# A change to a kernel

A Trainium2 kernel in raw Bass. Each change is traced through the code before it is run; then its result is given, and at the end why.

## The inputs

From the reference program:

~~~python
D_MODEL = 1024
BATCH = 1
SEQ = 256
DEPTH = 4
N_MIXERS = 3
N_A_LAYERS = (DEPTH + 2) // 3
N_B_LAYERS = (DEPTH + 1) // 3
N_C_LAYERS = DEPTH // 3
RMS_EPS = 1e-6
A_EXPAND = 128
A_HEADS = D_MODEL // A_EXPAND
A_HEAD_V = D_MODEL // A_HEADS
A_CHUNK = 64
B_HEAD_DIM = 128
B_HEADS = D_MODEL // B_HEAD_DIM
B_BLOCK = 256
B_TOPK = 3
B_QUERY_BLOCK = 128
REL_BUCKETS = 32
REL_MAX_DISTANCE = 1024
C_WINDOWS = (2, 4, 8, 16)
C_GROUPS = len(C_WINDOWS)
C_GROUP_DIM = D_MODEL // C_GROUPS
D_FF = 4 * D_MODEL
kernel_name = "hybrid_hgrn2_moba_pool_decoder"
_drawn_inputs = setup_inputs
def setup_inputs(seed: int = 0) -> dict:
    key = jax.random.key(seed)
    ks = jax.random.split(key, 16)
    def nrm(k, shape, fan_in):
        return jax.random.normal(k, shape, jnp.float32) * (fan_in ** -0.5)
    def gain(k, shape, s=0.05):
        return 1.0 + s * jax.random.normal(k, shape, jnp.float32)
    return {
        'x': jax.random.normal(ks[0], (BATCH, SEQ, D_MODEL), jnp.float32),
        'norm_mix': gain(ks[1], (DEPTH, D_MODEL)),
        'norm_mlp': gain(ks[2], (DEPTH, D_MODEL)),
        'norm_final': gain(ks[3], (D_MODEL,)),
        'a_w_in': nrm(ks[4], (N_A_LAYERS, D_MODEL, 4 * D_MODEL), D_MODEL),
        'a_lower_bound': jax.random.normal(ks[5], (N_A_LAYERS, A_HEADS * A_EXPAND), jnp.float32),
        'a_head_norm': gain(ks[6], (N_A_LAYERS, A_HEAD_V)),
        'a_w_out': nrm(ks[7], (N_A_LAYERS, D_MODEL, D_MODEL), D_MODEL),
        'b_w_qkv': nrm(ks[8], (N_B_LAYERS, D_MODEL, 3 * D_MODEL), D_MODEL),
        'b_w_out': nrm(ks[9], (N_B_LAYERS, D_MODEL, D_MODEL), D_MODEL),
        'rel_bias': 0.3 * jax.random.normal(ks[10], (REL_BUCKETS, B_HEADS), jnp.float32),
        'c_w_group': nrm(ks[11], (N_C_LAYERS, C_GROUPS, C_GROUP_DIM, C_GROUP_DIM), C_GROUP_DIM),
        'c_scale': gain(ks[12], (N_C_LAYERS, D_MODEL), 0.1),
        'mlp_w1': nrm(ks[13], (DEPTH, D_MODEL, D_FF), D_MODEL),
        'mlp_w2': nrm(ks[14], (DEPTH, D_FF, D_MODEL), D_FF),
    }
def setup_inputs(seed=0):
    import zlib
    import numpy as np
    out = dict(_drawn_inputs(seed))
    spreads = {}
    factors = {'a_lower_bound': 3.053}
    for name, (base, spread) in spreads.items():
        noise = np.random.default_rng([zlib.crc32(name.encode()), seed]).standard_normal(out[name].shape)
        drawn = base * np.exp(spread * noise) if base else spread * noise
        out[name] = __import__('jax').numpy.asarray(drawn.astype(out[name].dtype))
    for name, factor in factors.items():
        out[name] = (out[name] * factor).astype(out[name].dtype)
    return out
~~~

## The kernel

This version passes the check below. Parts that the changes do not touch are left out, as marked.

~~~python
from contextlib import ExitStack
import numpy as np
import concourse.bass as bass
from concourse import mybir
P = 128
ALU = mybir.AluOpType
ACT = mybir.ActivationFunctionType
AX = mybir.AxisListType
F32 = mybir.dt.float32
F32R = mybir.dt.float32r
U8 = mybir.dt.uint8
SEQ, D, DFF, DEPTH, HEADS, BUCKETS = 256, 1024, 4096, 4, 8, 32
# ... lines 13 to 55 left out
    def did(self, ins, sem=None, value=None):
        key = "own" if sem is None else sem.name
        self.counts[key] = self.counts.get(key, 0) + 1 if value is None else value
        ins.then_inc(self.own if sem is None else sem, 1)
        self.last = (self.own if sem is None else sem, self.counts[key])
# ... lines 61 to 63 left out
def build_decoder(nc, x, norm_mix, norm_mlp, norm_final, a_w_in, a_lower_bound, a_head_norm, a_w_out,
# ... lines 65 to 96 left out
    with ctx:
# ... lines 98 to 108 left out
        arena = sb("arena", [P, 12800])
# ... lines 110 to 117 left out
        masks = sb("masks", [P, 10, P], U8)
# ... lines 119 to 147 left out
        cmb = carve(11776, 4, P)
# ... lines 149 to 191 left out
        acc = [ctx.enter_context(nc.psum_tensor(f"acc{i}", [P, 512], F32)) for i in range(4)]
# ... lines 193 to 209 left out
        act_chain, dve_chain, pool_chain = sem("act_chain"), sem("dve_chain"), sem("pool_chain")
# ... lines 211 to 218 left out
        p_done, k_done, k_sb, g_mm, g_read, cross_sb = ([sem("p_done0"), sem("p_done1")], sem("k_done"), sem("k_sb"), sem("g_mm"), sem("g_read"),
# ... lines 220 to 281 left out
        def wait_level_taken(eng, j, level):
            quad, at = divmod(level, 8)
            if at == 7:
                eng.wait_ge(cross_sb, 2 * j + quad + 1)
            else:
                eng.wait_ge(g_read, 14 * j + 7 * quad + at + 1)
# ... lines 288 to 365 left out
        def _(pe):
# ... lines 367 to 612 left out
                    mm = pe.matmul(o[:, P:SEQ], vt[1], weights[:, h, SEQ:SEQ + P], start=False, stop=True)
                mm.then_inc(o_mm, 1)
            for layer in range(DEPTH):
                n = mix_norm(layer)
                g0, b0 = first_group[f"in{layer}"], first_bank[f"in{layer}"]
                need = lambda kt, n=n: need_x(n, kt)
                j = layer // 3
                if layer % 3 == 0:
                    free = mixer_banks(layer, 2)
                    def acc_read(k):
                        pe.wait_ge(y_sb, 4 * (layer - 1) + k + 1)
                    def first_norm(quarters=[0]):
                        quarters[0] += 1
                        if quarters[0] == 1:
                            token_column(0)
                        if quarters[0] == 2:
                            other_gains()
                    if layer == 0:
                        first_group_products(g0, need)
                        ones_mm(0)
                        group("T", g0 + 1, 2, free, need, first_norm)
                    else:
                        group("T", g0, 0, acc_read, need, norm_steps(n), acc[0:2], early=True, half_used=unit_free)
                        group("T", g0 + 1, 2, free, need)
                    def level_product(level):
                        if level >= 2:
                            wait_level_taken(pe, j, level - 2)
                        elif level == 0 and layer == 0:
                            pe.wait_ge(gains_sb, 2)
                        gb = acc[2 + level % 2]
                        pe.wait_ge(p_done[level // 8], 8 * j + level % 8 + 1)
                        quad, lev = divmod(level, 8)
                        if lev == 7:
                            pe.wait_ge(k_done, 14 * j + 7 * quad + 7)
                        else:
                            pe.wait_ge(k_sb, 14 * j + 7 * quad + lev + 1)
                        for h in range(4):
                            at = 1024 * quad + h * P
                            if lev == 7:
                                pk, pq = kq[:, quad, 0, h, :], qf[:, quad, 1, h, :]
                            else:
                                pk = pick[lev % 2][:, h * P:(h + 1) * P]
                                pq = halves(flat_qf, at, LEVELS[lev], True, P)
                            mm = pe.matmul(gb[:, h * P:(h + 1) * P], pk, pq, start=True, stop=True)
                        mm.then_inc(g_mm, 1)
                    def diagonal_products(quad):
                        pe.wait_ge(fk_done, 4 * j + 2 * (quad + 1))
                        pe.wait_ge(silu_done, 8 * j + 2 * (quad + 1))
                        for tile in range(TT):
                            gb = acc[tile] if quad else misc[tile]
                            for h in range(4):
                                mm = pe.matmul(gb[:, h * P:(h + 1) * P], kq[:, quad, tile, h, :], qq[:, quad, tile, h, :],
                                               start=True, stop=True)
                            mm.then_inc(diag_mm, 1)
                    def quad_outputs(quad):
                        pe.wait_ge(part_done, 2 * j + quad + 1)
                        pe.wait_ge(diag_read, 4 * j + 2 * quad + 2)
                        pe.wait_ge(cross_sb, 2 * j + quad + 1)
                        pe.wait_ge(bank_free, free_count(layer) + 8 + 4 * quad)
                        for tile in range(TT):
                            for i in range(4):
                                h = 4 * quad + i
                                o = o_banks[2 * quad + tile][:, i * P:(i + 1) * P]
                                v0, v1 = (v[:, t, h * P:(h + 1) * P] for t in range(TT))
                                mm = pe.matmul(o, att[:, i, tile, :], v0, start=True, stop=tile == 0)
                                if tile:
                                    mm = pe.matmul(o, att[:, i, 2, :], v1, start=False, stop=True)
                            mm.then_inc(o_mm, 1)
                    def back_to_features(quad):
                        pe.wait_ge(on_done, 4 * j + 2 * quad + 2)
                        if quad == 0:
                            pe.wait_ge(diag_read, 4 * j + 4)
                        else:
                            pe.wait_ge(ol_done, o_count(layer) + 2)
                        for i in range(2):
                            for h in range(2):
                                for tile in range(TT):
                                    at = (2 * i + h) * P
                                    mm = pe.transpose(acc[i][:, (h * TT + tile) * P:(h * TT + tile + 1) * P],
# ... lines 692 to 698 stand in the diff
                        if quarters[0] in level_at:
                            level_product(level_at[quarters[0]])
                        quarters[0] += 1
                    for c, kind in enumerate("TTWWWW"):
                        group(kind, g0 + 2 + c, 4 + 2 * c, free, need, some_steps, early=c == 2)
                    go = first_group[f"out{layer}"]
                    def out_half(k, half):
                        for q in range(2):
                            f = 2 * k + q
                            mm = t_block(go + f // 4, out_banks[k], q, f % 4, need_out, 4 * half, 4 * half + 4, (oh, ol))
                        return mm
                    asked = set()
                    def need_out(kt):
                        if kt // 2 not in asked:
                            asked.add(kt // 2)
                            pe.wait_ge(ol_done, o_count(layer) + kt // 2 + 1)
                    out_half(0, 0)
                    out_half(1, 0)
                    pe.wait_ge(bank_free, free_count(layer) + 14)
                    out_half(2, 0)
                    back_to_features(1)
                    out_half(3, 0)
                    for k in range(4):
                        out_half(k, 1).then_inc(bank_ready, 1)
                elif layer % 3 == 1:
                    pe.wait_ge(tab_in, 32)
                    pe.wait_ge(pool_const, 4)
                    pe.wait_ge(y_sb, 4 * (layer - 1) + 3)
                    pe.matmul(acc[2][0:HEADS, :], tab[:, :], bucket, start=True, stop=True).then_inc(bias_row_mm, 1)
                    def s_step(h):
                        s = acc[h % 2]
                        pe.wait_ge(bank_free, free_count(layer) + 4 * (h // 4 + 1))
                        if h >= 2:
                            pe.wait_ge(s_read, h - 1)
                        pe.matmul(s[:, 0:P], qT[:, h, 0:P], kT[:, h, 0:P], start=True, stop=True)
                        mm = pe.matmul(s[:, P:3 * P], qT[:, h, P:SEQ], kT[:, h, :], start=True, stop=True,
                                       skip_group_check=True)
                        mm.then_inc(s_mm, 1)
                    def p_step(h):
                        pe.wait_ge(sscaled, 2 * (h + 1))
                        if h >= 2:
                            pe.wait_ge(p_sb, h - 1)
                        for q in range(3):
                            mm = pe.transpose(acc[2 + h % 2][:, q * P:(q + 1) * P], probs[:, h % 2, q * P:(q + 1) * P],
                                              ident[:, :])
                        mm.then_inc(p_mm, 1)
                    quarter = [0]
                    def some_steps():
                        h, odd = divmod(quarter[0], 2)
                        if not odd and 0 <= h - 4 < HEADS:
                            s_step(h - 4)
                        if odd and 0 <= h - 5 < HEADS:
                            p_step(h - 5)
                        quarter[0] += 1
                    def bank_wait(k):
                        if k < 2:
                            pe.wait_ge(y_sb, 4 * (layer - 1) + k + 1)
                        elif k >= 4:
                            pe.wait_ge(bank_free, free_count(layer) + k - 1)
                    for c in range(6):
                        group("TTTTWW"[c], g0 + c, 2 * c, bank_wait, need,
                              some_steps if c else norm_steps(n, some_steps), hb if c else acc[0:2], early=c == 0)
                    while quarter[0] < 2 * (HEADS + 5):
                        some_steps()
                    pe.wait_ge(bank_free, free_count(layer) + 12)
                    for h2 in range(4):
                        pe.wait_ge(p_sb, (2, 4, HEADS - 1, HEADS)[h2])
                        outputs(pT, h2)
                if layer % 3 == 1:
                    go, bo = first_group[f"out{layer}"], first_bank[f"out{layer}"]
                    need_o = lambda kt, layer=layer: pe.wait_ge(ol_done, o_count(layer) + kt // 2 + 1)
                    state = {"asked": 0}
                    def need_o_once(kt):
                        if state["asked"] <= kt:
                            state["asked"] = kt + 1
                            need_o(kt)
                    for c in range(2):
                        group("T", go + c, 2 * c, lambda k: None, need_o_once, banks=out_banks[2 * c:2 * c + 2],
                              x_=(oh, ol))
# ... lines 778 to 834 left out
        def _(act):
# ... lines 836 to 891 left out
            for layer in range(DEPTH):
# ... lines 893 to 916 left out
                if layer % 3 == 0:
# ... lines 918 to 959 left out
                    def first_level(quad):
# ... lines 961 to 963 left out
                        act.activation(cmb, acc[2][:, :].rearrange("p (h x) -> p h x", h=4), ACT.Copy).then_inc(g_read, 1)
# ... lines 965 to 972 left out
                        act.wait_ge(att_zero, j + 1)
                        if quad:
                            act.wait_ge(o_mm, o_count(layer) + 2)
                        act.activation(att[:, :, 1, :], acc[3][:, :].rearrange("p (h x) -> p h x", h=4), ACT.Copy)\
                            .then_inc(cross_sb, 1)
                    def o_squares(quad):
                        act.wait_ge(p_done[quad], 8 * j + 2)
                        for tile in range(TT):
                            act.wait_ge(o_mm, o_count(layer) + 2 * quad + tile + 1)
                            for i in range(4):
                                at = 8 * quad + 4 * tile + i
                                ch.did(act.activation(hn_flat[:, P * at:P * at + P],
                                                      o_banks[2 * quad + tile][:, i * P:(i + 1) * P], ACT.Square,
                                                      accum_out=small[:, at:at + 1]))
                    def o_rstd(quad):
                        r = small[:, 8 * quad:8 * quad + 8]
                        ch.settle()
                        ch.did(act.activation(r, r, ACT.Ln, scale=1.0 / P, bias=eps_col[:, :]))
                        ch.settle()
                        act.activation(r, r, ACT.Exp, scale=-0.5).then_inc(ors_done, 1)
                    def o_hi(p):
                        act.wait_ge(on_T, 4 * j + p + 1)
                        act.activation(oh[:, 2 * p:2 * p + 2, :], acc[p % 2][:, :].rearrange("p (a b) -> p a b", a=2),
                                       ACT.Copy, scale=gains[:, 72 + j:73 + j]).then_inc(oh_done, 1)
                    def k_pick(level):
                        quad, lev = divmod(level, 8)
                        if lev == 0:
                            act.wait_ge(fk_done, 4 * j + 2 * quad + 2)
                            if quad:
                                act.wait_ge(g_mm, 16 * j + 7)
                        else:
                            act.wait_ge(k_done, 14 * j + 7 * quad + lev)
                            if lev >= 2:
                                act.wait_ge(g_mm, 16 * j + level - 1)
                            elif quad:
                                act.wait_ge(g_mm, 16 * j + 6)
                        m = LEVELS[lev]
                        act.activation(pick[lev % 2].rearrange("p (a s x) -> p a s x", s=2, x=m),
                                       halves(flat_k, 1024 * quad, m, False), ACT.Copy).then_inc(k_sb, 1)
                    out0 = first_group[f"out{layer}"]
                    split_unit(g0 + 2, 0, free=j + 1)
                    sigmoids(0)
                    split_unit(g0 + 2, 1)
                    sigmoids(1)
                    silu(0)
                    for quarter in range(24):
                        if quarter % 2 == 0:
                            split_unit(g0 + 3 + quarter // 4, quarter // 2 % 2)
                        if quarter in (4, 13):
                            first_level(quarter // 13)
                        if quarter == 12:
                            cross_copy(0)
                            k_pick(9)
                        level = level_at.get(quarter - 1)
                        if level is not None and level % 8 < 5:
                            k_pick(level + 2)
                        if quarter == 0:
                            silu(1)
                        if quarter == 1:
                            k_pick(0)
                        if quarter == 3:
                            k_pick(1)
                        if quarter in (2, 4):
                            sigmoids(1 + quarter // 2)
                        if quarter in (6, 8):
                            silu(quarter // 2 - 1)
                        if quarter == 11:
                            k_pick(8)
                        if quarter in (11, 12):
                            v_copy(quarter - 11)
                        if quarter == 15:
                            silu(4)
                            o_squares(0)
                            o_rstd(0)
                        if quarter == 17:
                            silu(5)
                        if quarter == 18:
                            v_copy(2)
                        if quarter == 20:
# ... lines 1052 to 1060 stand in the diff
                    silu(7)
                    o_hi(2)
                    o_hi(3)
                    split_unit(out0 + 1, 1)
                elif layer % 3 == 1:
                    def softmax(h):
                        act.wait_ge(smax, h + 1)
                        for t, cs in ((0, slice(0, P)), (1, slice(P, 3 * P))):
                            k = 2 * (h % 2) + t
                            ins = act.activation(probs[:, h % 2, cs], probs[:, h % 2, cs], ACT.Exp,
                                                 bias=small[:, 4 + k:5 + k], accum_out=small[:, 8 + k:9 + k])
                            ins.then_inc(sexp, 1)
                    def pt_copy(h):
                        act.wait_ge(p_mm, h + 1)
                        act.activation(pT[:, h, :], acc[2 + h % 2][:, 0:3 * P], ACT.Copy).then_inc(p_sb, 1)
                    for k in range(12):
                        if k > 1:
                            split_unit(g0 + 1 + k // 2, k % 2)
                        if k >= 4:
                            softmax(k - 4)
                        if k >= 5:
                            pt_copy(k - 5)
                    pt_copy(7)
                    for p in range(4):
                        act.wait_ge(o_mm, o_count(layer) + p + 1)
                        act.activation(oh[:, 2 * p:2 * p + 2, :],
                                       o_banks[p][:, :].rearrange("p (a b) -> p a b", a=2), ACT.Copy)\
                            .then_inc(oh_done, 1)
                    split(g0 + 7)
                else:
                    for c in range(2):
                        for t in range(TT):
                            act.wait_ge(bank_ready, b0 + 2 * c + t + 1)
                            act.activation(yh[:, t, c * CH:(c + 1) * CH], acc[2 * c + t][:, :], ACT.Copy,
                                           scale=rcol[:, t:t + 1]).then_inc(yh_done, 1)
                    split_unit(g0 + 1, 1)
                g = first_group[f"mlp{layer}"]
                take_x(n + 1, {} if layer % 3 == 2 else {1: lambda: split_unit(g, 0), 3: lambda: split_unit(g, 1)})
                g, b = first_group[f"mlp{layer}"], first_bank[f"mlp{layer}"]
                r0 = 2 * NCH * layer
                def hidden(par, b_at, r_at, down_at=None, first=False):
                    for i in range(2):
                        act.wait_ge(bank_ready, b_at + (i + 1))
                        if not first:
                            act.wait_ge(hh_done, r_at + (i - 1))
                        act.activation(act_u[:, i, :].rearrange("p (a b) -> p a b", a=2), up_pairs[i][:, :, SEQ:2 * SEQ],
                                       ACT.Copy).then_inc(low_sb, 1)
                        if first and i == 0:
                            rms(n + 1)
                            split_unit(g + 2, 0)
                        act.wait_ge(scaled_done, r_at + (i + 1))
                        if not first:
                            act.wait_ge(hl_done, r_at + (i - 1))
                        act.activation(act_s[:, i, :], act_u[:, i, :], ACT.Square)
                        if down_at is not None:
                            act.wait_ge(down_done, down_at)
                        act.activation(hh[:, par, 2 * i:2 * i + 2, :],
                                       act_u[:, i, :].rearrange("p (a b) -> p a b", a=2), ACT.Square)\
                            .then_inc(hh_done, 1)
                split(g + 1)
                hidden(0, b, r0, first=True)
                split_unit(g + 2, 1)
                hidden(1, b + 2, r0 + 2)
                split(g + 3)
                with act.Fori(0, (NCH - 2) // 2) as it:
                    for c in range(2):
                        split(g + 4 + 2 * c, it)
                        hidden(c, 4 * it + (b + 4 + 2 * c), 4 * it + (r0 + 4 + 2 * c),
                               2 * it + ((NCH - 1) * layer + 1 + c))
                        split(g + 5 + 2 * c, it)
                if layer == 2:
                    after_dve()
                    turn(act.activation(bounds[:, 3:5, :], bounds[:, 1:3, :], ACT.Exp))
                if g + 2 * NCH < n_groups:
                    if layer == 1:
                        act.wait_ge(band_loaded, 16)
                    split(g + 2 * NCH)
                if layer == 2:
                    after_dve()
# ... lines 1140 to 1173 left out
        def _(dve):
# ... lines 1175 to 1247 left out
            ch.did(dve.tensor_copy(masks[:, :, :], masks_in))
# ... lines 1249 to 1255 left out
            for layer in range(DEPTH):
# ... lines 1257 to 1273 left out
                if layer % 3 == 0:
# ... lines 1275 to 1292 left out
                        if b < 2:
                            ch.did(scaled(out, acc[b][:, :]))
                        else:
                            ch.did(scaled(out, hb[b % 2][:, :]), bank_free, free_count(layer) + k - 1)
                    def f_bound(b):
                        ch.settle()
                        ch.did(dve.tensor_scalar(scratch[b % 2][0], scratch[b % 2][0], -SATURATED, SATURATED,
                                                 ALU.max, ALU.min), f_z)
                    def f_c(b):
                        if layer == 3:
                            dve.wait_ge(fk_done, 4 * j + b + 1)
                            for h in range(2):
                                f = bank_of(ff, b)[:, h, :, :]
                                ins = dve.tensor_scalar(f, f, bounds[:, 3, 2 * b + h:2 * b + h + 1], None, ALU.add)
                            ch.did(ins, f_ready)
                    def q_evict(b):
                        k = (2, 3, 6, 7)[b]
                        dve.wait_ge(bank_ready, b0 + k + 1)
                        ch.did(scaled(bank_of(qq, b), hb[k % 2][:, :]), bank_free, free_count(layer) + k - 1)
                        ch.settle()
                        z = tokens_of(qq, b)
                        ch.did(dve.tensor_scalar(z, z, -SATURATED, None, ALU.max), silu_z)
                    def q_silu(b):
                        dve.wait_ge(sig_done, 8 * j + b + 1)
                        ch.settle()
                        ch.did(dve.tensor_tensor(tokens_of(qq, b), tokens_of(qq, b),
                                                 scratch[b % 2][1].rearrange("p (t x) -> p t x", t=TT), ALU.mult), silu_done)
                    def gate_evict(i):
                        k = gate_bank(i)
                        if i == 0:
                            dve.wait_ge(g_mm, 16 * j + 8)
                            dve.wait_ge(diag_mm, 4 * j + 2)
                        if i % 2 == 0:
                            dve.wait_ge(bank_free, free_count(layer) + k - 2)
                        dve.wait_ge(bank_ready, b0 + k + 1)
                        ch.did(dve.tensor_scalar(gz[i], hb[i % 2][:, :], rcol[:, i % 2:i % 2 + 1], -SATURATED,
                                                 ALU.mult, ALU.max), bank_free, free_count(layer) + k - 1)
                    def gate_silu(i):
                        dve.wait_ge(sig_done, 8 * j + 5 + i)
                        ch.settle()
                        ch.did(dve.tensor_tensor(gz[i], gz[i], scratch[i % 2][1], ALU.mult), silu_done)
                    def factors(quad):
                        dve.wait_ge(fk_done, 4 * j + 2 * quad + 2)
                        ch.settle()
                        own = slice(1024 * quad, 1024 * quad + 1024)
                        ch.did(dve.tensor_tensor(flat_qf[:, own], flat_q[:, own], hn_flat[:, own], ALU.mult), p_done[quad])
                    def operands(level):
                        quad, lev = divmod(level, 8)
                        at, m = 1024 * quad, LEVELS[lev - 1]
                        dve.wait_ge(g_mm, 16 * j + level)
                        if lev == 1:
                            dve.wait_ge(tree_ready, 2 * j + quad + 1)
                        ch.settle()
                        if lev == 7:
                            q = whole_tile(flat_qf, at + 512)
                            ch.did(dve.tensor_tensor(q, q, tile_totals(quad, 1), ALU.mult), p_done[quad])
                        else:
                            q = halves(flat_qf, at, m, True)
                            ch.did(dve.tensor_tensor(q, q, other_totals(quad, m, True), ALU.mult), p_done[quad])
                    def key_operands(level):
                        quad, lev = divmod(level, 8)
                        at, m = 1024 * quad, LEVELS[lev - 1]
                        dve.wait_ge(k_sb, 14 * j + 7 * quad + lev)
                        if lev == 1:
                            dve.wait_ge(diag_mm, 4 * j + 2 * quad + 2)
                            dve.wait_ge(tree_ready, 2 * j + quad + 1)
                        ch.settle()
                        if lev == 7:
                            k = whole_tile(flat_k, at)
                            ch.did(dve.tensor_tensor(k, k, tile_totals(quad, 0), ALU.mult), k_done)
                        else:
                            k = halves(flat_k, at, m, False)
                            ch.did(dve.tensor_tensor(k, k, other_totals(quad, m, False), ALU.mult), k_done)
                    def over_heads(mask):
                        return mask.rearrange("p (h x) -> p h x", h=1).to_broadcast([P, 4, P])
                    def select(level):
                        dve.wait_ge(g_mm, 16 * j + level + 1)
                        gb = acc[2 + level % 2][:, :].rearrange("p (h x) -> p h x", h=4)
                        if level % 8 == 1:
                            dve.wait_ge(g_read, 14 * j + 7 * (level // 8) + 1)
                        ch.settle()
                        ch.did(dve.copy_predicated(cmb, over_heads(masks[:, level % 8, :]), gb), g_read)
                    def diagonals(quad):
                        if quad:
                            dve.wait_ge(o_mm, o_count(layer) + 2)
                        else:
                            dve.wait_ge(att_zero, j + 1)
                        for tile in range(TT):
                            dve.wait_ge(diag_mm, 4 * j + 2 * quad + tile + 1)
                            own = (acc if quad else misc)[tile][:, :].rearrange("p (h x) -> p h x", h=4)
                            ch.did(dve.copy_predicated(att[:, :, 2 * tile, :], over_heads(masks[:, 7, :]), own), diag_read)
                    def part_tiles(quad):
                        ch.settle()
                        ch.did(dve.copy_predicated(att[:, :, 0, :], over_heads(masks[:, 8, :]), cmb))
                        ch.did(dve.copy_predicated(att[:, :, 2, :], over_heads(masks[:, 9, :]), cmb), part_done)
                        ch.settle()
                    out0 = first_group[f"out{layer}"]
                    def o_norm(i):
                        quad, tile = divmod(i, 2)
                        dve.wait_ge(ors_done, 2 * j + quad + 1)
                        ch.settle()
                        for h in range(4):
                            own, at = slice(h * P, h * P + P), 8 * quad + 4 * tile + h
                            ins = dve.scalar_tensor_tensor(out=gz[i][:, own], in0=o_banks[i][:, own],
                                                           scalar=small[:, at:at + 1], in1=gz[i][:, own],
                                                           op0=ALU.mult, op1=ALU.mult)
                        ch.did(ins, on_done)
                    def o_lo(p):
                        dve.wait_ge(oh_done, o_count(layer) + p + 1)
                        ch.did(dve.scalar_tensor_tensor(out=ol[:, 2 * p:2 * p + 2, :],
                                                        in0=acc[p % 2][:, :].rearrange("p (a b) -> p a b", a=2),
                                                        scalar=gains[:, 72 + j:73 + j],
                                                        in1=oh[:, 2 * p:2 * p + 2, :].bitcast(F32),
                                                        op0=ALU.mult, op1=ALU.subtract), ol_done)
                    dve.wait_ge(rstd_ready, n + 1)
                    f_evict(0)
                    f_bound(0)
                    f_evict(1)
                    f_bound(1)
                    split_unit(g0 + 2, 0)
                    column(n)
                    if layer == 0:
                        dve.wait_ge(gains_T, 2)
                        ch.did(dve.tensor_copy(gains[:, 32:90], acc[2][:, 32:90]), gains_sb)
                    q_evict(0)
                    split_unit(g0 + 2, 1)
# ... lines 1419 to 1426 stand in the diff
                            key_operands(9)
                            part_tiles(0)
                            diagonals(0)
                        level = level_at.get(quarter - 1)
                        if level is not None and level % 8 != 7:
                            operands(level + 1)
                            if level % 8 < 6:
                                key_operands(level + 2)
                            if level % 8:
                                select(level)
                        if quarter == 0:
                            q_evict(1)
                        if quarter in (2, 4):
                            f_evict(1 + quarter // 2)
                            f_bound(1 + quarter // 2)
                        if quarter in (14, 16):
                            gate_evict(quarter // 2 - 7)
                        if quarter == 1:
                            q_silu(0)
                            q_silu(1)
                            factors(0)
                        if quarter in (4, 6):
# ... lines 1449 to 1463 stand in the diff
                            split_unit(g0 + 3 + quarter // 4, quarter // 2 % 2)
                        if quarter == 9:
                            q_silu(3)
                        if quarter == 22:
                            split_unit(out0, 1)
                        if quarter == 23:
                            o_lo(0)
                            o_lo(1)
                            gate_silu(2)
                    o_norm(2)
                    gate_evict(3)
                    split_unit(out0 + 1, 0)
                    gate_silu(3)
                    o_norm(3)
                    o_lo(2)
                    o_lo(3)
                    split_unit(out0 + 1, 1)
                elif layer % 3 == 1:
                    def row_max(h):
                        dve.wait_ge(s_mm, h + 1)
                        k = 2 * (h % 2)
                        if h >= 2:
                            dve.wait_ge(p_mm, h - 1)
                        ch.settle()
                        if h == 0:
                            dve.wait_ge(bias_in, 16 * 2)
                        ch.did(dve.tensor_tensor(probs[:, h % 2, 0:P], acc[h % 2][:, 0:P], bias_back[:, h, ::-1], ALU.add))
                        ch.did(dve.tensor_tensor(probs[:, h % 2, P:2 * P], acc[h % 2][:, P:2 * P], bias_two[:, h, 0:P],
                                                 ALU.add))
                        ch.did(dve.tensor_tensor(probs[:, h % 2, 2 * P:3 * P], acc[h % 2][:, 2 * P:3 * P],
                                                 bias_two[:, h, SEQ - 1:P - 1:-1], ALU.add), s_read)
                        if h >= 2:
                            dve.wait_ge(sexp, 2 * (h - 1))
                        ch.settle()
                        ch.did(dve.tensor_reduce(small[:, k:k + 1], probs[:, h % 2, 0:P], AX.X, ALU.max))
                        ch.did(dve.tensor_reduce(small[:, k + 1:k + 2], probs[:, h % 2, P:3 * P], AX.X, ALU.max))
                        ch.settle()
                        ch.did(dve.tensor_scalar(small[:, 4 + k:6 + k], small[:, k:k + 2], -1.0, None, ALU.mult), smax)
                    def normalise(h):
                        k = 2 * (h % 2)
                        dve.wait_ge(sexp, 2 * (h + 1))
                        ch.settle()
                        ch.did(dve.reciprocal(small[:, 12 + k:14 + k], small[:, 8 + k:10 + k]))
                        ch.settle()
                        for t, cs in ((0, slice(0, P)), (1, slice(P, 3 * P))):
                            ch.did(dve.tensor_scalar(probs[:, h % 2, cs], probs[:, h % 2, cs],
                                                     small[:, 12 + k + t:13 + k + t], None, ALU.mult), sscaled)
                    column(n)
                    def empty(k):
                        dve.wait_ge(bank_ready, b0 + k + 1)
                        c, i = divmod(k, 2)
                        h = 4 * (c // 2) + 2 * i
                        r = rstd[:, :].rearrange("p (a b) -> p a b", a=1).to_broadcast([P, 2, SEQ])
                        z = (hb if c else acc)[i][:, :].rearrange("p (a b) -> p a b", a=2)
                        if c >= 4:
                            ins = dve.tensor_scalar(v[:, i, (c - 4) * CH:(c - 3) * CH], hb[i][:, :],
                                                    rcol[:, i:i + 1], None, ALU.mult)
                        elif c % 2 == 0:
                            ins = dve.scalar_tensor_tensor(out=qT[:, h:h + 2, :], in0=z, scalar=float(P) ** -0.5,
                                                           in1=r, op0=ALU.mult, op1=ALU.mult)
                        else:
                            ins = dve.tensor_tensor(kT[:, h:h + 2, :], z, r, ALU.mult)
                        ch.did(ins, bank_free, free_count(layer) + k + 1)
                    for k in range(12):
                        if k:
                            empty(k - 1)
                        if k >= 4:
                            row_max(k - 4)
                        if 1 < k < 11:
                            split_unit(g0 + 1 + k // 2, k % 2)
                        if k >= 4:
                            normalise(k - 4)
                    empty(11)
                    split_unit(g0 + 6, 1)
                    for p in range(4):
                        dve.wait_ge(oh_done, o_count(layer) + p + 1)
                        ch.did(dve.tensor_tensor(ol[:, 2 * p:2 * p + 2, :],
                                                 o_banks[p][:, :].rearrange("p (a b) -> p a b", a=2),
                                                 oh[:, 2 * p:2 * p + 2, :].bitcast(F32), ALU.subtract), ol_done)
# ... lines 1543 to 1730 left out
~~~

## The check

Each version is built for the chip and then run in the instruction-level simulator with its race detector on. The run must end, and the outputs must be finite and agree with the reference within bounds. A version can fail by a data race, a semaphore race, a deadlock, NaN or inf, wrong values, a read of memory that it has not written, or a refusal by the build. The simulator fills memory that was never written with NaN and refuses most reads of bytes that still belong to an earlier tile. The race detector takes semaphore waits and drains, with what follows from them, as order. Queue order serves between TensorE's matmuls and transposes, except in the row-tile case below; on another engine it does not order a compute instruction's write after an earlier compute instruction's read, whatever the distance. It also counts as data races, when nothing orders them, two engines on one PSUM bank and 32-partition quadrant, reads included; two matmuls from different row tiles of one tiling mode into one bank and quadrant; and two Pool instructions in which different Q7 cores both read or both write the same 16 partitions, the cores being counted from each operand's start partition. A wait on an engine's compute instruction covers its earlier compute instructions. Most reads of SBUF or PSUM bytes last written under another tensor's name are refused, padding included.

## Change 1, to the kernel above

~~~diff
--- before.py
+++ after.py
@@ -692,7 +692,7 @@
                                                       gz[2 * quad + tile][:, at:at + P], ident[:, :])
                             mm.then_inc(on_T, 1)
                     also = {2: lambda: diagonal_products(0), 11: lambda: diagonal_products(1), 13: lambda: quad_outputs(0),
-                            21: lambda: (back_to_features(0), quad_outputs(1))}
+                            21: lambda: (quad_outputs(1), back_to_features(0))}
                     def some_steps(quarters=[0]):
                         if quarters[0] in also:
                             also[quarters[0]]()
@@ -1052,9 +1052,9 @@
                             v_copy(3)
                             cross_copy(1)
                         if quarter == 22:
+                            o_squares(1)
                             o_hi(0)
                             o_hi(1)
-                            o_squares(1)
                             o_rstd(1)
                             silu(6)
                     split_unit(out0 + 1, 0)
@@ -1419,8 +1419,8 @@
                     f_c(0)
                     f_c(1)
                     for quarter in range(24):
-                        if quarter in (6, 8):
-                            q_evict(quarter // 2 - 1)
+                        if quarter == 6:
+                            q_evict(2)
                         if quarter == 3:
                             key_operands(1)
                         if quarter == 12:
@@ -1449,15 +1449,17 @@
                             f_c(quarter // 2)
                         if quarter == 7:
                             q_silu(2)
+                            q_evict(3)
                         if quarter == 10:
                             factors(1)
                         if quarter in (16, 18):
                             gate_silu(quarter // 2 - 8)
-                        if quarter in (18, 20):
-                            o_norm(quarter // 2 - 9)
+                        if quarter == 18:
+                            o_norm(0)
                         if quarter == 20:
                             part_tiles(1)
                             diagonals(1)
+                            o_norm(1)
                         if quarter == 22:
                             gate_evict(2)
                         if quarter % 2 and quarter < 23:
~~~

### Trace

1. The hunks, in order.
- PE, step 21: `quad_outputs(1)` now precedes `back_to_features(0)`. Touched: `att`, `v`, `o_banks[2]`, `o_banks[3]`, `acc[0]`, `acc[1]`, `o_mm`, `on_T`.
- ACT, quarter 22: `o_squares(1)` moves ahead of both `o_hi`. Touched: upper `hn_flat`, `small[:, 8:16]`, `oh`.
- DVE: `q_evict(3)` leaves the head of quarter 8 for quarter 7, after `q_silu(2)`. Touched: `hb[1]`, `qq`, `bank_free`, `silu_z`.
- DVE: `o_norm(1)` moves behind `part_tiles(1)` and `diagonals(1)`. Touched: `gz[1]`, `o_banks[1]`, `on_done`.

2. PE swap: can `quad_outputs(1)` block on something that now follows it? With j=0 it waits `part_done` 2, `diag_read` 4, `cross_sb` 2 and `bank_free` free+12. The first two come from DVE quarter 20. `cross_copy(1)` and `v_copy(3)` are in ACT quarter 20. `diagonals(1)` needs `o_mm` base+2, produced by `quad_outputs(0)` at PE step 13, and `diag_mm` 4 from step 11. `cross_copy(1)` also asks base+2. None needs `on_T`, so no cycle arises here.

3. Does PE overwrite a bank still being read? The old order put `on_done` 4j+2 in front of `quad_outputs(1)`; now `o_norm(1)` may overlap it. `o_norm(1)` reads `o_banks[1]`, while the matmuls write `o_banks[2]` and `o_banks[3]`. The bank list is left out. Four separate live results are held there: `o_norm(i)` reads `o_banks[i]` for i 0 to 3. In the original, `back_to_features(0)` filled `acc[0:2]` just before `quad_outputs(1)` with no wait for `o_lo`, so indices 2 and 3 cannot be those banks. If they are `acc[2:4]`, `part_done` follows the DVE selects and `cross_sb` follows ACT's last copy of `acc[3]`. `back_to_features(0)` retains its own `on_done` 2 and `diag_read` 4 waits before overwriting `acc[0:2]`.

4. ACT: does `o_squares(1)` wait on a later instruction of its own? It wants `o_mm` base+3 and base+4. PE now issues these before the transposes, and of ACT they need only quarter 20. `o_hi(0)` then waits `on_T` 1, which needs `on_done` 2 from DVE quarter 20, not ACT quarter 22. DVE `o_lo(0)` in quarter 23 needs `oh_done`, reached afterwards. `o_norm(2)` needs `ors_done` 2, still after `o_rstd(1)`. The chain proceeds.

5. Which ordering did `o_squares(1)` lose? Formerly `on_T` 2 put it after `o_norm(1)` and the transposes of `gz[0:2]`. It writes `hn_flat[:, 1024:2048]` and `small[:, 8:16]`; `o_norm(1)` reads `small[:, 4:8]`, disjoint. `factors(1)` read that `hn_flat` range at quarter 10, covered by `p_done[1]` 8j+2. Whether `gz[0:2]` shares those bytes lies in left-out carving. The printed guards of `gate_evict(0)`, `g_mm` 8 and `diag_mm` 2, concern quad-0 operands; no printed line establishes an overlap.
`o_rstd(1)` begins with `ch.settle()`. The intervening `o_hi` calls bypass `did`, so `last` remains the final square and the statistics are complete.

6. DVE `q_evict(3)`: k=7, so `bank_ready` b0+8. The group with c=1 fills banks 6 and 7 over steps 4 to 7, taking 24 quarters for six groups. Can PE reach the end while DVE waits inside quarter 7? Its split `g0+3` was issued in ACT quarters 0, 2 and DVE quarters 1, 3. A level L at step 7 needs `operands(L)`, `key_operands(L)` and `select(L-2)`, each keyed to an earlier level at step at most 6. The block `level = level_at.get(quarter - 1)` therefore issues them by quarter 7, ahead of the moved call. The matching `k_pick` is likewise at ACT quarter at most 7. ACT `silu(2)` needs `q_evict(2)` from DVE quarter 6. PE can finish bank 7.

7. Do semaphore counts change meaning? `bank_free` values are 1, 2 for q0, q1; then the f evictions at quarters 2 and 4; 5 for q2 and 6 for q3. ACT's first `v_copy` is quarter 11, so 6 remains next. `silu_z` keeps order q2, q3, gates. `q_evict` settles between write and clamp, and `qq` block 3 differs from the block `q_silu(2)` handles.

8. `o_norm(1)`: did `part_tiles(1)` rely on its wait before overwriting `att`? `o_norm(0)` at quarter 18 already waits `ors_done` 2j+1. ACT reached that after `o_mm` base+2, so the `att` reads of quad 0 are complete. `part_tiles(1)` settles earlier selects, and `diagonals(1)` follows its final settle. `gate_silu(1)` ran at quarter 18, and `o_norm(1)` settles before reading `gz[1]`. `on_done` still numbers tiles 1, 2.

9. No new operand or storage is introduced. The riskiest access is the earlier `hn_flat` write, closed for the known reader by `act.wait_ge(p_done[quad], 8 * j + 2)`; unseen aliasing is the residual doubt. The dependency chains finish and the counters retain their meanings. The forecast is a pass.

Verdict before the run: it passes the check (chance of passing: 79 in 100).

### Result

The version failed with a data race.

~~~text
RaceCondition: Single-core race (core 0)
READ(arena) without proper synchronization with prior op WRITE(arena) which is DVE instruction #113, but this READ is only synchronized with DVE instructions through #112.
Prior Instruction I-7743 : DVE CopyPredicated wait:S[p_done1]>=8 out=[dt.float32@arena_set+11776:[[12800, 128], [1, 512]]] in=[dt.uint8@masks_set+768:[[1280, 128], [0, 4], [1, 128]], dt.float32@acc2_set:[[512, 128], [1, 512]]]  update:S[g_read]++1
Current Instruction I-7747 : DVE CopyPredicated wait:S[g_read]>=12 out=[dt.float32@arena_set+10240:[[12800, 128], [384, 4], [1, 128]]] in=[dt.uint8@masks_set+1024:[[1280, 128], [0, 4], [1, 128]], dt.float32@arena_set+11776:[[12800, 128], [1, 512]]]  update:S[dve_chain]++1
~~~

## Trying a fix

The prior instruction writes `cmb` (arena 11776) with mask 768/128 = 6 after `p_done1` 8, so it is `select(14)`, DVE #113. The current one reads `cmb` with mask 8 into `att` (10240): the first copy of `part_tiles(1)`. Its `settle` waits `g_read` 12. DVE's `did` counts only its own 6 + 6 selects, while ACT's `first_level` adds one per quad. After `select(14)` the semaphore stands at 14, so 12 does not prove #113 complete. Before the change, `o_norm(1)` stood between them, and the settle waited on its `on_done`, which covers the select; moving it exposed the undercount. In quad 0, `key_operands(9)` still supplies such a cover. The repair must record the true total, 14j + 7 quad + level % 8 + 1. Passing it to `did` in `select` mends every settle after a select, where a wait in `part_tiles` mends one.

~~~diff
--- before.py
+++ after.py
@@ -1372,5 +1372,6 @@
                             dve.wait_ge(g_read, 14 * j + 7 * (level // 8) + 1)
                         ch.settle()
-                        ch.did(dve.copy_predicated(cmb, over_heads(masks[:, level % 8, :]), gb), g_read)
+                        ch.did(dve.copy_predicated(cmb, over_heads(masks[:, level % 8, :]), gb), g_read,
+                               14 * j + 7 * (level // 8) + level % 8 + 1)
                     def diagonals(quad):
                         if quad:
~~~

The settle now waits `g_read` 14, or 28 at j=1, reachable only once `select(14)` has finished. Each recorded total includes ACT increments that the first select of its quad already awaited, so no deadlock arises. ACT's first increment for quad 1 likely follows level 8's product, which waits for total 7. The remaining risk is a hidden fault of the reordering: possible aliasing of upper `hn_flat` with `gz`, or a bank named in left-out lines. A pass is likelier than not. Chance of passing: 77 in 100.

The patched version passed the check.

The pass confirms that recording the true `g_read` total in `did` cures the fault; the patched version was not run on a chip. The one hunk adds no separate wait and keeps all four moves. The printed `bank_free` records already give their totals this way. That ACT's next `g_read` increment follows level 8's product rests on left-out lines of `first_level`, as the forecast marked, and the unseen carving of `gz` stayed a guess before the run.

## Why change 1 failed

The deciding rule is the check's: on DVE only a semaphore wait or a drain orders a read after an earlier write, and a count proves an instruction finished only if it includes the other engines' increments that can arrive before that instruction's own. The Trainium skill's VectorE page says DRAIN does not make a same-engine read-after-write safe, but its measured stale cases are a scalar operand and a tail read. Harm to this full-width in-order read is unclear.

The trace in hindsight. Step 8 failed at "`part_tiles(1)` settles earlier selects". It assumed that `ch.settle()` always waits for the newest instruction and never computed the recorded value.

The printed `wait_level_taken`, with `14 * j + 7 * quad + at + 1`, shows seven increments per quad against DVE's six selects, so the mismatch could be found by reading. Step 8 asked what `part_tiles(1)` took from the moved `o_norm(1)` only for the overwrite of `att`, not for the read of `cmb`.

Step 7 recounted `bank_free` and `silu_z` but not `g_read`, so step 9's "the counters retain their meanings" was unsupported: DVE's record of this counter was already off, and the move made that matter. Step 3's "`part_done` follows the DVE selects" stands, because PE's wait on that later DVE instruction covers DVE's earlier ones whatever the settle waited for. Step 7 also lists the gates under `silu_z`, but the printed `gate_evict` raises only `bank_free`; that slip played no part in the failure. `level_at` and the body of `settle` are left out, but the message confirms that the last record was the select's. The patched version keeps the other moves and passed, so the doubt about `hn_flat` in steps 5 and 9 did not show as a fault.

To carry over. When a move takes away the instruction just before a same-engine settle, find which record the settle then uses and compare its value with the semaphore's real count, especially if another engine also increments that semaphore.
